# A change to a kernel

A Trainium2 kernel in Tile. Each change is traced through the code before it is run; then its result is given, and at the end why.

## The inputs

From the reference program:

~~~python
D_MODEL = 1024
BATCH = 1
SEQ = 2048
DEPTH = 1
DEC_BATCH = 8
DEC_SEQ = 16
PAST_LEN = 256
CHUNK = 64
MIX_WIDTH = D_MODEL
HG_WIDTH = MIX_WIDTH // 2
HG_HEAD_DIM = 128
HG_HEADS = HG_WIDTH // HG_HEAD_DIM
ATT_WIDTH = MIX_WIDTH - HG_WIDTH
ATT_HEAD_DIM = 64
ATT_HEADS = ATT_WIDTH // ATT_HEAD_DIM
LEFT_CHUNKS = 8
ATT_REACH = LEFT_CHUNKS * CHUNK
BAND = ATT_REACH + CHUNK
REL_CLIP = 128
N_REL = 2 * REL_CLIP + 1
D_FF = 4 * D_MODEL
IN_WIDTH = 4 * HG_WIDTH + 3 * ATT_WIDTH
SPLITS = [HG_WIDTH, 2 * HG_WIDTH, 3 * HG_WIDTH, 4 * HG_WIDTH,
          4 * HG_WIDTH + ATT_WIDTH, 4 * HG_WIDTH + 2 * ATT_WIDTH]
EPS = 1e-6
NEG = -1e30
kernel_name = 'hymba_hgrn2_chunkband_stream_step'
_drawn_inputs = setup_inputs
def setup_inputs(seed: int = 0) -> dict:
    key = jax.random.key(seed)
    ks = jax.random.split(key, 16)
    n = lambda k, shape, s: (jax.random.normal(k, shape, jnp.float32) * s)
    att_cache_len = min(ATT_REACH, PAST_LEN)
    return {
        'x_prompt': n(ks[0], (BATCH, SEQ, D_MODEL), 1.0),
        'x_sample': n(ks[1], (DEC_BATCH, DEC_SEQ, D_MODEL), 1.0),
        'state_hgrn': n(ks[2], (DEPTH, DEC_BATCH, HG_HEADS, HG_HEAD_DIM, HG_HEAD_DIM), 0.5),
        'cache_k': n(ks[3], (DEPTH, DEC_BATCH, att_cache_len, ATT_HEADS, ATT_HEAD_DIM), 1.0),
        'cache_v': n(ks[4], (DEPTH, DEC_BATCH, att_cache_len, ATT_HEADS, ATT_HEAD_DIM), 1.0),
        'lb_param': n(ks[5], (DEPTH, HG_WIDTH), 0.5),
        'norm1_g': 1.0 + n(ks[6], (DEPTH, D_MODEL), 0.1),
        'w_in': n(ks[7], (DEPTH, D_MODEL, IN_WIDTH), D_MODEL ** -0.5),
        'hg_norm_g': 1.0 + n(ks[8], (DEPTH, HG_WIDTH), 0.1),
        'rel_bias': n(ks[9], (DEPTH, ATT_HEADS, N_REL), 0.5),
        'att_norm_g': 1.0 + n(ks[10], (DEPTH, ATT_WIDTH), 0.1),
        'w_out': n(ks[11], (DEPTH, MIX_WIDTH, D_MODEL), MIX_WIDTH ** -0.5),
        'norm2_g': 1.0 + n(ks[12], (DEPTH, D_MODEL), 0.1),
        'w_up': n(ks[13], (DEPTH, D_MODEL, D_FF), D_MODEL ** -0.5),
        'w_down': n(ks[14], (DEPTH, D_FF, D_MODEL), 0.5 * D_FF ** -0.5),
        'final_norm_g': 1.0 + n(ks[15], (D_MODEL,), 0.1),
    }
def setup_inputs(seed=0):
    import zlib
    import numpy as np
    out = dict(_drawn_inputs(seed))
    spreads = {}
    factors = {}
    for name, (base, spread) in spreads.items():
        noise = np.random.default_rng([zlib.crc32(name.encode()), seed]).standard_normal(out[name].shape)
        drawn = base * np.exp(spread * noise) if base else spread * noise
        out[name] = __import__('jax').numpy.asarray(drawn.astype(out[name].dtype))
    for name, factor in factors.items():
        out[name] = (out[name] * factor).astype(out[name].dtype)
    return out
~~~

## The kernel

This version passes the check below. Parts that the changes do not touch are left out, as marked.

~~~python
from contextlib import ExitStack
import concourse.bass as bass
import concourse.tile as tile
from concourse import mybir
from concourse.masks import make_identity
from concourse._compat import with_exitstack
F32 = mybir.dt.float32
F32R = mybir.dt.float32r
BF16 = mybir.dt.bfloat16
U8 = mybir.dt.uint8
AF = mybir.ActivationFunctionType
ALU = mybir.AluOpType
PSUM = bass.MemoryType.PSUM
DRAM = bass.MemoryType.DRAM
P = 128
D = 1024
KT = D // P
NPT = 16
NTT = 17
HGH = 4
AH = 8
DFF = 4096
EPS = 1e-6
BIG = 1e30
WC = 256
GROUPS = [[0, 1, 16], [2, 3, 4], [5, 6, 7], [8, 9, 10], [11, 12, 13], [14, 15]]
GROUPS_M = [list(range(0, 5)), list(range(5, 11)), list(range(11, 17))]
TODO = [("p", 0), ("p", 1)]
for _g in range(2, len(GROUPS)):
    TODO += [("p", _g), ("o", range(3 * _g - 6, 3 * _g - 3))]
TODO.append(("o", range(12, 14)))
NV = 10
HN = KT * P * max(len(x) for x in GROUPS_M)
def splits(n):
    k = -(-n // 512)
    s = n // k
    return [(i * s, s) for i in range(k)]
LAG1, LAG = 18.0, 36.0
class Ctx:
    pass
def consts(c, pool):
    nc = c.nc
    c.ident = pool.tile([P, P], F32, name="ident")
    make_identity(nc, c.ident)
# ... lines 45 to 51 stand in the diff
    n = a.shape[-1]
    t = pool.tile([P, n], F32, name=name)
    c.nc.sync.dma_start(out=t, in_=a.broadcast_to([P, n]))
    return t
def gain_rows(c, t, a, ps_pool, tag):
    nc = c.nc
    n = a.shape[-1]
    nc.sync.dma_start(out=t[0:1, :], in_=a)
    def spread():
        for o in range(0, n, 512):
            ps = ps_pool.tile([P, 512], F32, tag=tag, name="grow_ps")
            nc.tensor.matmul(ps, c.ones[0:1, :], t[0:1, o:o + 512], start=True, stop=True)
            nc.scalar.copy(t[:, o:o + 512], ps)
    return spread
def rsq(c, ss, n, width, key="", r=None):
    nc = c.nc
    if r is None:
        r = c.small.tile([P, 8], F32, tag="r" + key, name="r", bufs=4)
    nc.gpsimd.tensor_scalar(out=r[:, :n], in0=ss, scalar1=1.0 / width, scalar2=EPS,
                            op0=ALU.mult, op1=ALU.add)
# ... lines 72 to 79 left out
def rows(c, prompt, sample, t):
    return prompt[t * P:(t + 1) * P, :] if t < NPT else sample
def transpose_split(c, src, hi, lo, col, nk=KT):
    nc = c.nc
    for k0 in range(0, nk, 4):
        ps = c.ps_tx.tile([P, 4, P], F32, tag=c.ps_tx_tag, name="tx")
# ... lines 86 to 95 left out
def weave(a, na, b, nb):
    done = [0.0, 0.0]
# ... lines 98 to 100 left out
    while any(live):
# ... lines 102 to 116 left out
        else:
            done[i] += w
            idle = 0
            yield w
def run(gen):
    for w in gen:
        assert w is not None
class HT:
    def __init__(self, c, tiles):
        self.c, self.tiles, self.next, self.ld = c, tiles, 0, []
        self.hi, self.lo = c.hT
    def ready(self):
        return True
    def pre(self, n=1):
        while n and len(self.ld) < len(self.tiles) and self.ready():
            self.ld.append(self.load(self.tiles[len(self.ld)]))
            n -= 1
    def add(self):
        j = self.next
        if j == len(self.tiles) or not self.ready():
            return
        self.next += 1
        self.pre(j + 1 - len(self.ld))
        self.put(self.ld[j], slice(j * P, (j + 1) * P))
# ... lines 141 to 154 stand in the diff
    def put(self, x, col):
        c, nc = self.c, self.c.nc
        xT, rb = x
        ps = c.ps_tx.tile([P, 4, P], F32, tag=c.ps_tx_tag, name="rT")[:, 0, :]
        nc.tensor.matmul(ps, rb, c.ident, start=True, stop=True)
        nc.vector.tensor_tensor(out=xT, in0=xT, in1=ps[:, None, :].broadcast_to([P, KT, P]), op=ALU.mult)
# ... lines 161 to 168 stand in the diff
    for t in list(tiles) + [None]:
        if x is not None:
            token_scale(c, last, x)
        if t is not None:
            last, x = t, c.xst.tile([P, D], F32, tag="x", name="x")
            c.nc.scalar.dma_start(out=x, in_=rows(c, c.x_prompt, c.x_sample, t))
        yield
class OT(HT):
    def __init__(self, c, tiles, ready=lambda: True):
        super().__init__(c, tiles)
        self.ready = ready
    def load(self, t):
        c = self.c
        og = c.xin.tile([P, D], F32, tag="x", name="og")
        c.nc.sync.dma_start(out=og, in_=c.og[t * P:(t + 1) * P, :])
        return og
    def put(self, og, col):
        transpose_split(self.c, og, self.hi, self.lo, col.start)
def wpools(c, s, bufs, raws, xs):
    c.xin = s.enter_context(c.tc.tile_pool(reuse_waits="tile", name="xin", bufs=xs))
    c.junk = s.enter_context(c.tc.tile_pool(reuse_waits="tile", name="junk", bufs=1))
    c.wraw = s.enter_context(c.tc.tile_pool(reuse_waits="tile", name="wraw", bufs=raws))
    c.wsp = s.enter_context(c.tc.tile_pool(reuse_waits="tile", name="wsp", bufs=bufs))
RAW, PIECE, NPIECE = 1024, 512, 8
class W:
    def __init__(self, c, w, ncol=WC, pool=None):
        nc = c.nc
        self.p = []
        self.kp = kp = PIECE // ncol
        for r0 in range(0, w.shape[1], RAW):
            raw = c.wraw.tile([P, RAW], F32, tag="wraw", name="wraw")
            nc.sync.dma_start(out=raw, in_=w[:, r0:r0 + RAW])
            for o in range(0, RAW, PIECE):
                self.p.append(tuple(x.rearrange("p (k c) -> p k c", k=kp)
                                    for x in wsplit(c, raw[:, o:o + PIECE], pool)))
    def hi(self, k, s):
# ... lines 205 to 248 stand in the diff
    for gi in range(len(GROUPS_M)):
        for i in range(DFF // 512):
            if not gi or (gi == len(GROUPS_M) - 1 and i == DFF // 512 - 1):
# ... lines 252 to 263 stand in the diff
        while at < len(srcs) and cur + used + srcs[at][0] <= NPIECE:
            ahead.append((srcs[at][0], srcs[at][1]()))
            used += srcs[at][0]
            at += 1
    ahead.append((srcs[0][0], srcs[0][1]()))
    used, at = srcs[0][0], 1
    yield None
    while ahead:
        n, w = ahead.pop(0)
# ... lines 273 to 275 left out
def mm3(c, ps, pairs, parts=1):
    nc = c.nc
    n = len(pairs)
    for i, (lh, ll, rh, rl) in enumerate(pairs):
        nc.tensor.matmul(ps, lh, rh, start=(i == 0), stop=False)
        nc.tensor.matmul(ps, lh, rl, start=False, stop=False)
        nc.tensor.matmul(ps, ll, rh, start=False, stop=(i == n - 1))
        if (i + 1) % (n // parts) == 0 and i + 1 < n:
            yield
PARTS = 2
Y1, Y2 = 1.7, 1.7
def proj_fm(c, w, hT, n, parts=PARTS):
    hi, lo = hT.hi, hT.lo
# ... lines 289 to 291 left out
            ps = c.ps_mm.tile([P, 512], F32, tag="mm", name="mm")[:, :cn]
# ... lines 293 to 296 left out
def proj_tm(c, w, hT, js, parts=PARTS):
    hi, lo = hT.hi, hT.lo
    full = slice(0, WC)
    for j in js:
        ts = slice(j * P, (j + 1) * P)
        ps = c.ps_mm.tile([P, 512], F32, tag="mm", name="mm")[:, :WC]
        for _ in mm3(c, ps, [(hi[:, k, ts], lo[:, k, ts], w.hi(k, full), w.lo(k, full)) for k in range(KT)], parts):
            yield j, None
        yield j, ps
def fm_cost(cs):
    return 0.01 * (cs.stop - cs.start) / PARTS
TM_COST = 2.6 / PARTS
def lower_bound(c, pool):
# ... lines 310 to 314 left out
    row = c.small.tile([P, P], F32, tag="rb", name="rb", bufs=3)[0:4, :]
    nc.sync.dma_start(out=row, in_=c.lb_param.rearrange("o (h p) -> (o h) p", p=P))
    ps = c.ps_tx.tile([P, 4, P], F32, tag=c.ps_tx_tag, name="lbT")[:, 0, :4]
    nc.tensor.transpose(ps, row, c.ident[0:4, 0:4])
# ... lines 319 to 321 left out
    nc.vector.tensor_tensor(out=a, in0=a, in1=mx, op=ALU.subtract)
    nc.scalar.activation(e, a, AF.Exp)
    nc.vector.reciprocal(a, e)
    nc.vector.tensor_tensor(out=e, in0=e, in1=a, op=ALU.mult)
    nc.vector.tensor_tensor(out=c.lb, in0=e, in1=e, op=ALU.subtract)
    nc.vector.tensor_scalar(out=c.lb1, in0=c.lb, scalar1=-1.0, scalar2=1.0, op0=ALU.mult, op1=ALU.add)
def hgrn_proj(c, gs, start):
    nc = c.nc
    hT = start
    GMAX = max(len(x) for x in GROUPS) * P
    flat = c.qf
    b = c.h0p.tile([P, HN], F32, tag="h_lo", name="bias")
    c.bias = b[:, :AH * 640].rearrange("p (h k) -> p h k", h=AH)
    c.oa = b[:, AH * 640:AH * 640 + D]
# ... lines 336 to 363 stand in the diff
                    for x in (2 * o, 2 * o + HGH * GMAX))
        for ch in range(2):
            w = next(c.ws)
            for f, cs, ps in proj_fm(c, w, hT, n):
                if ps is None:
                    yield fm_cost(cs)
# ... lines 370 to 376 stand in the diff
                yield fm_cost(cs)
        if 1 <= gi <= 4:
            att_bias(c, 2 * gi - 2, 2)
        for ch in range(2):
            w = next(c.ws)
            for f, cs, ps in proj_fm(c, w, hT, n):
# ... lines 383 to 407 stand in the diff
    c.hT0 = hT
def hgrn_tile(c, g, j, t, seq):
    nc = c.nc
    sample = t == NPT
    ts = slice(j * P, (j + 1) * P)
    q, f = g.q[:, :, ts], g.f[:, :, ts]
    top = 16 if sample else P
    qp = c.hw.tile([P, HGH, P], F32, tag="qp", name="qp")
    ks = c.hw.tile([P, HGH, P], F32, tag="ks", name="ks")
    tp = c.hw.tile([P, HGH * P], F32, tag="tp", name="tp")
    sc = c.hw.tile([P, HGH, P], F32, tag="sc", name="sc")
    nc.vector.tensor_tensor(out=qp, in0=q, in1=f, op=ALU.mult)
    nc.scalar.activation(ks, f, AF.Copy, bias=1.0, scale=-1.0)
    ps = c.ps_sc.tile([P, HGH, P], F32, tag=f"sc{seq % 2}", name="ps_sc")
    for h in range(HGH):
        nc.tensor.matmul(ps[:, h, :], ks[:, h, :], q[:, h, :], start=True, stop=True)
    nc.vector.tensor_tensor(out=sc, in0=ps, in1=c.ident[:, None, :].broadcast_to([P, HGH, P]), op=ALU.mult)
# ... lines 425 to 427 left out
        ps = c.ps_sc.tile([P, HGH, P], F32, tag=f"sc{seq % 2}", name="ps_sc")
# ... lines 429 to 462 left out
    v, gate = g.v[j], g.gate[j]
    ps = c.ps_st.tile([P, HGH, P], F32, tag="st", name="ps_kt")
# ... lines 465 to 468 left out
    po = c.ps_o.tile([P, HGH, P], F32, tag="o", name="ps_o")
    vv = v.rearrange("p (h d) -> p h d", h=HGH)
    if not sample:
        first = t == 0
# ... lines 473 to 511 left out
    ss = c.small.tile([P, 4], F32, tag="ss4", name="ss4", bufs=4)
    junk = c.junk.tile([P, P], BF16, tag="junkh", name="junk")
    for h in range(HGH):
        nc.scalar.activation(junk, po[:, h, :], AF.Square, accum_out=ss[:, h:h + 1])
    r = rsq(c, ss, 4, 128, "h")
    ob = c.ob.tile([P, 512], F32, tag="ob", name="ob")
    for h in range(HGH):
        hs = slice(h * P, (h + 1) * P)
        nc.vector.scalar_tensor_tensor(out=ob[:, hs], in0=po[:, h, :], scalar=r[:, h:h + 1], in1=gate[:, hs],
                                       op0=ALU.mult, op1=ALU.mult)
# ... lines 522 to 524 left out
def phase_hgrn(c):
    tc, nc = c.tc, c.nc
    with ExitStack() as s:
        def pool(name, bufs, **k):
            return s.enter_context(tc.tile_pool(reuse_waits="tile", name=name, bufs=bufs, **k))
        cp = pool("h_const", 1)
        c.xst = pool("h_xst", 1)
        c.smp = pool("h_smp", 1)
        c.sig = pool("h_sig", 2)
# ... lines 534 to 555 stand in the diff
        nc.sync.dma_start(out=mf, in_=c.m_lev)
        nc.vector.tensor_copy(c.lmask.rearrange("p l (h t) -> p l h t", h=HGH),
                              mf.rearrange("p (l t) -> p l t", l=5)[:, :, None, :].broadcast_to([P, 5, HGH, 64]))
        c.brow = cp.tile([P, 8], F32, name="brow")
        nc.sync.dma_start(out=c.brow, in_=c.m_row)
        c.qm = [cp.tile([P, 4 * 144], F32, name=f"qm{i}") for i in range(2)]
        for x in c.qm:
            nc.gpsimd.memset(x, 0.0)
        c.hgain = cp.tile([P, 512], F32, name="hgain")
        c.hgain_put = gain_rows(c, c.hgain, c.hg_g, c.ps_tx, c.ps_tx_tag)
        gs = [Ctx() for _ in GROUPS]
        for g in gs:
            g.ready = g.fq = False
        def turn(act):
            while True:
                idle = True
                for x in list(act):
                    w = next(x, 0)
# ... lines 574 to 576 left out
                    if w is not None:
# ... lines 578 to 608 left out
def att_group(c, g, tiles):
    nc = c.nc
    tiles = [t for t in tiles if t < NPT]
    oT = c.ob.tile([P, 3, 4, P], F32, tag="oT", name="oT", bufs=1)
    rs = [c.small.tile([P, AH], F32, tag=f"rsum{j}", name="rs") for j in range(len(tiles))]
    for ft in range(4):
        while g.nk <= ft or (ft >= 2 and not g.nv):
            yield None
        poT = c.ps_po.tile([P, 4, P], F32, tag="po", name="ps_oT")
        q, ql = g.q[ft]
        for j, i in enumerate(tiles):
            nk = min(i, 4) + 1
            Wn = nk * P
            k0 = 512 + j * P + P - Wn
# ... lines 623 to 626 left out
            Ss = [c.ps_s.tile([P, 2, 512], F32, tag="S", name="S") for _ in range(2)]
# ... lines 628 to 668 left out
        ps = c.ps_po.tile([P, 4, P], F32, tag="po", name="tr")
# ... lines 670 to 679 left out
    g.fin = True
def att_sample(c, qbd, kraw, vs):
# ... lines 682 to 687 left out
    for b in range(8):
# ... lines 689 to 693 left out
        S = c.ps_smp.tile([P, 512], F32, tag="sp", name="S")
# ... lines 695 to 711 left out
        ps = c.ps_smp.tile([P, 4, P], F32, tag="sp", name="tr")
# ... lines 713 to 717 left out
        po = c.ps_smp.tile([P, 4, P], F32, tag="sp", name="ps_os")[:, :, :32]
# ... lines 719 to 726 left out
    for ft in range(4):
        po = c.ps_smp.tile([P, 8, 32], F32, tag="sp", name="ps_on")
# ... lines 729 to 733 left out
    ps = c.ps_smp.tile([P, 4, P], F32, tag="sp", name="tr")
    for ft in range(4):
        nc.tensor.transpose(ps[:, ft, :], oT[:, ft, :], c.ident)
    o = c.smp.tile([P, 512], F32, tag="oa", name="oa")
    nc.scalar.copy(o, ps.rearrange("p a b -> p (a b)"))
    att_finish(c, o, NPT)
def att_proj(c, gs):
    todo = TODO
    fin = {t: gs[g] for g, ts in enumerate(GROUPS) for t in ts}
# ... lines 743 to 747 left out
    hT, vt = c.hT0, c.vt
    for i, (kind, g) in enumerate(todo):
        nxt = src(i + 1)
        last = i == len(todo) - 1
# ... lines 752 to 755 left out
        hT = nxt
def out_group(c, oT, nxt, pool=None):
    nc = c.nc
    for ch in range(D // WC):
        w = W(c, c.w_out[ch], pool=pool) if pool else next(c.ws)
        cs = slice(ch * WC, (ch + 1) * WC)
# ... lines 762 to 774 left out
    for _, ps in proj_tm(c, w, oT, [j]):
# ... lines 776 to 787 left out
        for _, ps in proj_tm(c, w, hT, [j]):
# ... lines 789 to 791 left out
def att_proj_group(c, gs, gi, vt, hT, nxt):
    nc = c.nc
    GMAX = max(len(x) for x in GROUPS) * P
    g = gs[gi]
    tiles = GROUPS[gi]
# ... lines 797 to 805 left out
    for ch in range(2):
        w = next(c.ws)
        for f, cs, ps in proj_fm(c, w, hT, n):
# ... lines 809 to 823 left out
    for ch in range(2):
        w = next(c.ws)
        for f, cs, ps in proj_fm(c, w, hT, n):
# ... lines 827 to 830 left out
            raw = c.krp.tile([P, GMAX], F32, tag="kraw", name="kraw")[:, :n]
# ... lines 832 to 855 left out
        for _, ps in proj_tm(c, w, hT, [j]):
# ... lines 857 to 867 left out
def phase_att(c):
    tc, nc = c.tc, c.nc
    GMAX = max(len(x) for x in GROUPS) * P
    with ExitStack() as s:
        def pool(name, bufs, **k):
            return s.enter_context(tc.tile_pool(reuse_waits="tile", name=name, bufs=bufs, **k))
# ... lines 874 to 881 left out
        c.ps_mm = pool("a_psmm", 3, space=PSUM)
        c.ps_po = pool("a_pspo", 1, space=PSUM)
        c.ps_tx, c.ps_tx_tag = c.ps_mm, "mm"
# ... lines 885 to 891 left out
        gs = [Ctx() for _ in GROUPS]
# ... lines 893 to 899 left out
def h_tiles(pool, g):
    g.hi, g.lo = (pool.tile([P, HN], F32R, tag=x, name=x).rearrange("p (k n) -> p k n", k=KT)
                  for x in ("h_hi", "h_lo"))
def prepare(c, tiles, g, ready=None, g2=None):
# ... lines 904 to 917 left out
def sample_mixer(c):
    tc, nc = c.tc, c.nc
    with ExitStack() as s:
        c.smp = s.enter_context(tc.tile_pool(reuse_waits="tile", name="s_smp", bufs=1))
# ... lines 922 to 935 left out
    with ExitStack() as s:
        op = s.enter_context(tc.tile_pool(reuse_waits="tile", name="s_oT", bufs=1))
# ... lines 938 to 940 left out
        o.hi, o.lo = (op.tile([P, KT, 3 * P], F32R, name="sT_" + x) for x in ("hi", "lo"))
# ... lines 942 to 945 left out
def prepare_away(c, pool, tiles, hd):
    nc = c.nc
    hd = [x.rearrange("p (k n) -> p k n", k=KT) for x in hd]
    for j, t in enumerate(tiles):
# ... lines 950 to 952 left out
        for k0 in range(0, KT, 4):
            ps = c.ps_tx.tile([P, 4, P], F32, tag=c.ps_tx_tag, name="tx")
            for k in range(4):
                nc.tensor.transpose(ps[:, k, :], x2[:, (k0 + k) * P:(k0 + k + 1) * P], c.ident)
            hi = pool.tile([P, 4, P], F32R, tag="sthi", name="sthi")
            lo = pool.tile([P, 4, P], F32R, tag="stlo", name="stlo")
            nc.scalar.copy(hi, ps)
            nc.vector.tensor_tensor(out=lo, in0=ps, in1=hi.bitcast(F32), op=ALU.subtract)
            for d, x in zip(hd, (hi, lo)):
                nc.sync.dma_start(out=d[:, k0:k0 + 4, j * P:(j + 1) * P], in_=x.bitcast(F32))
        yield 1.0
def fetch(c, g, hd):
    h_tiles(c.h0p, g)
    for k in range(KT):
        for d, x in zip(hd, (g.hi, g.lo)):
            c.nc.sync.dma_start(out=x.bitcast(F32)[:, k, :], in_=d.rearrange("p (k n) -> p k n", k=KT)[:, k, :])
def phase_mlp(c):
    tc, nc = c.tc, c.nc
    GMAX = max(len(g) for g in GROUPS_M) * P
    HALF = GMAX // 2
    full = slice(0, 512)
    top = ExitStack()
    base = top.enter_context(ExitStack())
    def pool(s, name, bufs, **k):
        return s.enter_context(tc.tile_pool(reuse_waits="tile", name=name, bufs=bufs, **k))
    cp = pool(base, "m_const", 1)
    c.ps_mm = pool(base, "m_psmm", 4, space=PSUM)
    c.ps_tx, c.ps_tx_tag = pool(base, "m_pstx", 2, space=PSUM), "tx"
# ... lines 981 to 987 stand in the diff
    def up(wu, g, n, dst, use=None):
        for f, cs, ps in proj_fm(c, wu, g, n, 1):
            u = dst(f, cs)
            nc.scalar.activation(u, ps, AF.Relu)
# ... lines 992 to 1000 stand in the diff
        if then:
            then()
        wd = next(c.ws)
        for j, y in enumerate(ys()):
            for dc, w in enumerate(wd):
                ps = c.ps_mm.tile([P, 512], F32, tag="mm", name="mm")
                list(mm3(c, ps, [at(k, j) + (w.hi(k, full), w.lo(k, full)) for k in range(2)]))
                ysl = y[:, dc * 512:(dc + 1) * 512]
                nc.vector.tensor_tensor(out=ysl, in0=ps, in1=ysl, op=ALU.add)
            yield j
    def group0(g, tiles, nxt):
# ... lines 1012 to 1017 stand in the diff
            def dst(f, cs):
                if not f and not cs.start:
                    st["h"], st["l"] = (pu.tile([P, 2, GMAX], F32R, tag=x, name=x) for x in ("uh", "ul"))
                return pu2.tile([P, 384], F32, tag="u2", name="u2")[:, :cs.stop - cs.start]
            def usplit(f, cs, u):
                h = st["h"][:, f, cs]
                nc.scalar.copy(h, u)
                nc.vector.tensor_tensor(out=st["l"][:, f, cs], in0=u, in1=h.bitcast(F32), op=ALU.subtract)
            def at(k, j):
                ts = slice(j * P, (j + 1) * P)
                return st["h"][:, k, ts], st["l"][:, k, ts]
            def get():
                if not ys:
                    for t in tiles:
                        y = py.tile([P, D], F32, tag="y", name="y")
                        nc.sync.dma_start(out=y, in_=c.x1[t * P:(t + 1) * P, :])
                        ys.append(y)
# ... lines 1035 to 1049 stand in the diff
            NF = DFF // 512
            for g, tiles, nxt in gs:
                last = g is gs[-1][0]
                e0, e1, e2 = ([pe.tile([P, 1024], F32, tag=f"e{i}{j}", name=f"e{i}") for j in range(3)] for i in range(3))
                e3 = [pe.tile([P, 512], F32, tag=f"e3{j}", name="e3") for j in range(3)]
                L, R = slice(0, 512), slice(512, 1024)
                acc = [[x[:, y] for x in e] for e, y in
                       ((e0, L), (e2, L), (e1, R), (e3, L), (e2, R), (e1, L), (e0, R))]
                def usplit(u):
                    h = po.tile([P, 2, HALF], F32R, tag="uh", name="uh")
                    l = po.tile([P, 2, HALF], F32R, tag="ul", name="ul")
                    nc.scalar.copy(h, u)
                    nc.vector.tensor_tensor(out=l, in0=u, in1=h.bitcast(F32), op=ALU.subtract)
                    return h, l
                def step(i):
                    a = [[pa.tile([P, 2, HALF], F32, tag=f"a{t}{k}", name="a") for k in range(2)] for t in range(2)]
                    ops = []
                    def use(f, cs, u):
                        if f and not cs.start:
                            ops.append(usplit(a[0][kh]))
                    for kh in range(2):
                        up(next(c.ws), g, GMAX, lambda f, cs: a[cs.start // HALF][kh][:, f, :], use)
                    if i == NF - 1 and nxt:
                        nxt()
                    def comb(out, p, q, op):
                        nc.gpsimd.tensor_tensor(out=out, in0=p, in1=q, op=op)
                    comb(a[0][0], a[0][0], a[1][0], ALU.subtract)
                    comb(a[1][0], a[1][0], a[1][1], ALU.add)
                    ops.append(usplit(a[1][0]))
                    def after(p):
                        if p == 0:
                            ops.append(usplit(a[1][1]))
                        elif p == 1:
                            ops.append(usplit(a[0][0]))
                            comb(a[1][1], a[1][1], a[0][0], ALU.subtract)
                        elif p == 2:
                            ops.append(usplit(a[1][1]))
                            comb(a[0][1], a[0][1], a[1][1], ALU.subtract)
                        elif p == 3:
                            ops.append(usplit(a[0][1]))
                    for p in range(7):
                        w = next(c.ws)
                        h, l = ops[p]
                        for j in range(3):
                            ts = slice(j * P, (j + 1) * P)
                            ps = c.ps_mm.tile([P, 512], F32, tag="mm", name="mm")
                            list(mm3(c, ps, [(h[:, k, ts], l[:, k, ts], w.hi(k, full), w.lo(k, full))
                                             for k in range(2)]))
                            if i:
                                nc.vector.tensor_tensor(out=acc[p][j], in0=ps, in1=acc[p][j], op=ALU.add)
# ... lines 1100 to 1129 stand in the diff
                def use(f, cs, u):
                    if f:
                        st[cs.start // HALF] = usplit(a0[cs.start // HALF])
                def at(k, j):
                    h, l = st[j // 3]
                    ts = slice((j % 3) * P, (j % 3 + 1) * P)
                    return h[:, k, ts], l[:, k, ts]
                for fc in range(2):
                    a0 = [pa.tile([P, 2, HALF], F32, tag=f"a{t}0", name="a") for t in range(2)]
                    for j in plain(g, tiles, lambda: ys, dst, use, at):
                        if fc:
                            if pend:
                                finish(*pend.pop())
                            pend.append((tiles[j], ys[j]))
                    yield 1.0
                finish(*pend.pop())
    h1, h2 = Ctx(), Ctx()
    def side():
        yield from sample_mixer(c)
        with ExitStack() as s:
            yield from prepare_away(c, pool(s, "m_st0", 2), GROUPS_M[1], c.hd[0])
    with base:
        run(weave(group0(c.h0, GROUPS_M[0], lambda: fetch(c, h1, c.hd[0])), 16.0, side(), 26.0))
        w = wino([(h1, GROUPS_M[1], lambda: fetch(c, h2, c.hd[1])), (h2, GROUPS_M[2], None)])
        sp = next(w)
        run(weave(w, 32.0, prepare_away(c, sp, GROUPS_M[2], c.hd[1]), 16.0))
@with_exitstack
def hymba_kernel(ctx, tc, x_prompt, x_sample, state_hgrn, cache_k, cache_v, lb_param, norm1_g, w_in,
                 hg_norm_g, bias_p, bias_s, att_norm_g, w_out, norm2_g, w_up, w_down, final_norm_g,
# ... lines 1159 to 1162 left out
    c.x_prompt, c.x_sample, c.state_in = x_prompt, x_sample, state_hgrn
    c.cache_k, c.cache_v, c.lb_param, c.w_in = cache_k, cache_v, lb_param, w_in
    c.hg_g, c.bias_p, c.bias_s, c.att_g, c.w_out = hg_norm_g, bias_p, bias_s, att_norm_g, w_out
    c.norm2_g, c.w_up, c.w_down, c.final_g, c.xT = norm2_g, w_up, w_down, final_norm_g, x_T
    c.m_lev, c.m_row = m_lev, m_row
    c.y_p, c.y_s, c.o_sp, c.o_kp, c.o_vp, c.o_ss, c.o_ks, c.o_vs = y_p, y_s, o_sp, o_kp, o_vp, o_ss, o_ks, o_vs
    def pool(name, bufs, **k):
        return ctx.enter_context(tc.tile_pool(reuse_waits="tile", name=name, bufs=bufs, **k))
    const = pool("const", 1)
    dram = pool("dram", 1, space=DRAM)
    c.small = pool("small", 2)
    consts(c, const)
    c.og = dram.tile([NTT * P, D], F32, name="og") if dbg is None else dbg
    c.x1 = dram.tile([NTT * P, D], F32, name="x1")
# ... lines 1177 to 1182 stand in the diff
    c.g1 = const.tile([P, KT], F32, name="g1")
    tc.nc.sync.dma_start(out=c.g1, in_=norm1_g)
    wpools(c, ctx, NPIECE, 2, 3)
    c.vt = {}
    with ExitStack() as s:
        c.vp0 = s.enter_context(tc.tile_pool(reuse_waits="tile", name="v0", bufs=3))
        hTp = s.enter_context(tc.tile_pool(reuse_waits="tile", name="hT", bufs=1))
        n = max(len(x) for x in GROUPS) * P
        c.hT = [hTp.tile([P, KT, n], F32R, name="hT_" + x) for x in ("hi", "lo")]
# ... lines 1192 to 1197 left out
_OUTS = [(2048, 1024), (128, 1024), (4, 128, 128), (512, 512), (512, 512),
         (8, 4, 128, 128), (512, 128), (128, 512)]
def _layout(inp):
    import numpy as np
    f = lambda a, *s: np.ascontiguousarray(np.asarray(a)).reshape(*s)
    rb = f(inp["rel_bias"], 8, 257)
    e = np.ascontiguousarray(np.concatenate([np.repeat(rb[:, :1], 511, axis=1), rb[:, :256]], axis=1))
    cut = lambda a, n: f(f(a, 8, 128, n, 256).transpose(2, 1, 0, 3), n, 128, 2048)
    xa = np.concatenate([f(inp["x_prompt"], 2048, 1024), f(inp["x_sample"], 128, 1024)])
# ... lines 1207 to 1232 left out
def kernel(**inputs):
# ... lines 1234 to 1238 left out
    for name, a in _layout(inputs):
        arrays["in_" + name] = a
        args.append(nc.dram_tensor("in_" + name, a.shape, mybir.dt.from_np(a.dtype), kind="ExternalInput").ap())
    for i, shape in enumerate(_OUTS):
        args.append(nc.dram_tensor(f"out_{i}", shape, F32, kind="ExternalOutput").ap())
# ... lines 1244 to 1246 left out
    y_p, y_s, sp, kp, vp, ss, ks, vs = (r[f"out_{i}"] for i in range(len(_OUTS)))
# ... lines 1248 to 1250 left out
~~~

## The check

Each version is built for the chip and then run in the instruction-level simulator with its race detector on. The run must end, and the outputs must be finite and agree with the reference within bounds. A version can fail by a data race, a semaphore race, a deadlock, NaN or inf, wrong values, a read of memory that it has not written, or a refusal by the build. The simulator fills memory that was never written with NaN and refuses most reads of bytes that still belong to an earlier tile. Tile gives a tile its slot at its first write; tiles of one tag take their slots in the order in which the code first writes them, while other ready work may be reordered; a deadlock over slots is found when the kernel is built.

## Change 1, to the kernel above

~~~diff
--- before.py
+++ after.py
@@ -45,7 +45,6 @@
     c.ones = pool.tile([P, P], F32, name="ones")
     nc.gpsimd.memset(c.ones, 1.0)
     c.r1 = pool.tile([P, NTT], F32, name="r1")
-    c.r1_known = set()
     c.mhalf = pool.tile([P, 8], F32, name="mhalf")
     nc.gpsimd.memset(c.mhalf, -0.5)
 def gain_tile(c, pool, name, a):
@@ -141,14 +140,10 @@
         self.pre()
     def load(self, t):
         c, nc = self.c, self.c.nc
-        first = t not in c.r1_known
-        if first:
-            token_scale(c, t, c.xfirst[t])
         xT = c.xin.tile([P, D], F32, tag="x", name="xT")
         nc.sync.dma_start(out=xT, in_=c.xT[t])
         xT = xT.rearrange("p (k t) -> p k t", k=KT)
-        eng = nc.vector if first and t != NPT else nc.gpsimd
-        eng.tensor_tensor(out=xT, in0=xT, in1=c.g1[:, :, None].broadcast_to([P, KT, P]), op=ALU.mult)
+        nc.gpsimd.tensor_tensor(out=xT, in0=xT, in1=c.g1[:, :, None].broadcast_to([P, KT, P]), op=ALU.mult)
         rb = c.small.tile([P, P], F32, tag="rb", name="rb", bufs=3)
         nc.scalar.activation(rb, c.ones, AF.Copy, scale=c.r1[:, t:t + 1])
         return xT, rb
@@ -161,8 +156,35 @@
         h = self.hi[:, :, col]
         nc.scalar.copy(h, xT)
         nc.vector.tensor_tensor(out=self.lo[:, :, col], in0=xT, in1=h.bitcast(F32), op=ALU.subtract)
+class RawHT(HT):
+    def load(self, t):
+        c = self.c
+        xT = c.xin.tile([P, D], F32, tag="x", name="xT")
+        c.nc.sync.dma_start(out=xT, in_=c.xT[t])
+        return xT.rearrange("p (k t) -> p k t", k=KT)
+    def put(self, xT, col):
+        c, nc = self.c, self.c.nc
+        for k in (slice(0, 4), slice(4, 8)):
+            x = xT[:, k, :]
+            nc.vector.tensor_tensor(out=x, in0=x, in1=c.g1[:, k, None].broadcast_to([P, 4, P]), op=ALU.mult)
+            h = self.hi[:, k, col]
+            nc.scalar.copy(h, x)
+            nc.vector.tensor_tensor(out=self.lo[:, k, col], in0=x, in1=h.bitcast(F32), op=ALU.subtract)
+    def put_next(self):
+        j = self.next
+        self.next += 1
+        self.put(self.ld[j], slice(j * P, (j + 1) * P))
+    def scale_rows(self, out):
+        c, nc = self.c, self.c.nc
+        n = len(self.tiles)
+        ps = c.ps_tx.tile([P, 4, P], F32, tag=c.ps_tx_tag, name="rT")
+        for j, t in enumerate(self.tiles):
+            rb = c.small.tile([P, P], F32, tag="rb", name="rb", bufs=3)
+            nc.scalar.activation(rb, c.ones, AF.Copy, scale=c.r1[:, t:t + 1])
+            nc.tensor.matmul(ps[:, j, :], rb, c.ident, start=True, stop=True)
+        self.rows = out
+        nc.scalar.copy(out.rearrange("p (a b) -> p a b", b=P), ps[:, :n, :])
 def token_scale(c, t, x):
-    c.r1_known.add(t)
     rsq(c, sumsq(c, x, D), 1, D, r=c.r1[:, t:t + 1])
 def token_scales(c, tiles):
     x = None
@@ -205,44 +227,66 @@
         return self.p[k // self.kp][0][:, k % self.kp, s]
     def lo(self, k, s):
         return self.p[k // self.kp][1][:, k % self.kp, s]
-class Down:
-    def __init__(self, c, i):
-        self.c = c
+class Quarters:
+    def __init__(self, c, pool, i, k):
+        self.c, self.pool, self.i = c, pool, i
+        self.ks = slice(k * PIECE, (k + 1) * PIECE)
         self.b = []
         for a in range(2):
             for b in range(2):
-                raw = c.wq.tile([P, 1024], F32, tag=f"b{a}{b}", name="wq")
-                c.nc.sync.dma_start(out=raw, in_=c.w_down[2 * i + a, b])
+                raw = pool.tile([P, PIECE], F32, tag=f"b{a}{b}", name="bq")
+                c.nc.gpsimd.dma_start(out=raw, in_=c.w_down[2 * i + a, b][:, self.ks])
                 self.b.append(raw)
-    def sub(self, out, x, y):
-        self.c.nc.gpsimd.tensor_tensor(out=self.b[out], in0=self.b[x], in1=self.b[y], op=ALU.subtract)
-    def parts(self, i):
-        if i == 2:
-            self.sub(0, 1, 0)
-        elif i == 3:
-            self.sub(0, 3, 0)
-            self.sub(2, 0, 2)
-        elif i == 4:
-            self.sub(1, 3, 1)
-        return WS(self.c, self.b[(0, 2, 0, 2, 1, 0, 3)[i]])
+    def sums(self):
+        b = self.b
+        for o, x, y in ((0, 1, 0), (1, 3, 1), (3, 3, 0), (2, 3, 2)):
+            self.c.nc.gpsimd.tensor_tensor(out=b[o], in0=b[x], in1=b[y], op=ALU.subtract)
+    def away(self):
+        for n, x in enumerate((0, 3, 1, 2)):
+            for d, y in zip(self.c.td[self.i][n], wsplit(self.c, self.b[x], self.pool)):
+                self.c.nc.gpsimd.dma_start(out=d[:, self.ks], in_=y.bitcast(F32))
 def wsplit(c, rw, pool=None):
     nc = c.nc
     hi = (pool or c.wsp).tile([P, PIECE], F32R, tag="whi", name="whi")
     lo = (pool or c.wsp).tile([P, PIECE], F32R, tag="wlo", name="wlo")
-    nc.scalar.copy(hi, rw)
-    nc.vector.tensor_tensor(out=lo, in0=rw, in1=hi.bitcast(F32), op=ALU.subtract)
+    h, l = hi, lo
+    if len(rw.shape) == 3:
+        h, l = (x.rearrange("p (c n) -> p c n", c=2) for x in (hi, lo))
+    nc.scalar.copy(h, rw)
+    nc.vector.tensor_tensor(out=l, in0=rw, in1=h.bitcast(F32), op=ALU.subtract)
     return hi, lo
-class WS(W):
-    def __init__(self, c, raw):
+class WT(W):
+    def __init__(self, c, d):
         self.kp = 1
-        self.p = [tuple(x.rearrange("p (k c) -> p k c", k=1) for x in wsplit(c, raw[:, o:o + PIECE]))
-                  for o in range(0, 1024, PIECE)]
+        self.p = []
+        for o in range(0, 1024, PIECE):
+            hi = c.wsp.tile([P, PIECE], F32R, tag="whi", name="whi")
+            lo = c.wsp.tile([P, PIECE], F32R, tag="wlo", name="wlo")
+            for x, y in zip((hi, lo), d):
+                c.nc.sync.dma_start(out=x.bitcast(F32), in_=y[:, o:o + PIECE])
+            self.p.append(tuple(x.rearrange("p (k c) -> p k c", k=1) for x in (hi, lo)))
+class W2(W):
+    def __init__(self, c, w, half):
+        self.kp = 1
+        self.p = []
+        for k0 in range(4 * half, 4 * half + 4, 2):
+            raw = c.wraw.tile([P, RAW], F32, tag="wraw", name="wraw")
+            c.nc.sync.dma_start(out=raw.rearrange("p (c x) -> p c x", c=2),
+                                in_=w[:, :, k0 * WC:(k0 + 2) * WC].rearrange("c p x -> p c x"))
+            r = raw.rearrange("p (c k n) -> p c k n", c=2, k=2)
+            for k in range(2):
+                self.p.append(tuple(x.rearrange("p (k c) -> p k c", k=1) for x in wsplit(c, r[:, :, k, :])))
+W512 = slice(0, 512)
 def wseq(c):
     def one(*a):
         return 4, lambda: W(c, *a)
     def two(fc):
         return 4, lambda: [W(c, c.w_down[fc, 0], 512), W(c, c.w_down[fc, 1], 512)]
-    srcs = [one(c.w_in[i]) for _ in GROUPS for i in (4, 2, 3, 0, 1, 5, 6, 7)]
+    def wide(b, half):
+        return 4, lambda: W2(c, c.w_in[b:b + 2], half)
+    srcs = []
+    for _ in GROUPS:
+        srcs += [wide(4, 0), wide(4, 1)] + [one(c.w_in[i]) for i in (2, 3, 0, 1)] + [wide(6, 0), wide(6, 1)]
     for kind, _ in TODO:
         srcs += [one(c.w_in[i]) for i in (12, 8, 9, 10, 11, 13)] if kind == "p" else \
             [one(c.w_out[i]) for i in range(D // WC)]
@@ -252,12 +296,12 @@
                 for fc in (2 * i, 2 * i + 1):
                     srcs += [one(c.w_up[fc]), two(fc)]
             else:
-                d = {}
-                def first(i=i, d=d):
-                    d[0] = Down(c, i)
-                    return d[0].parts(0)
-                srcs += [one(c.w_up[2 * i]), one(c.w_up[2 * i + 1]), (2, first)]
-                srcs += [(2, lambda x=x, d=d: d[0].parts(x)) for x in range(1, 7)]
+                srcs += [one(c.w_up[2 * i]), one(c.w_up[2 * i + 1])]
+                for x in ((0, 0), (1, 0), 0, 3, 2, 1, (1, 1)):
+                    if isinstance(x, tuple):
+                        srcs.append((2, lambda a=2 * i + x[0], b=x[1]: W(c, c.w_down[a, b], 512)))
+                    else:
+                        srcs.append((2, lambda i=i, x=x: WT(c, c.td[i][x])))
     ahead, used, at = [], 0, 0
     def fill(cur):
         nonlocal at, used
@@ -336,28 +380,45 @@
     for gi, g in enumerate(gs):
         tiles = GROUPS[gi]
         n = len(tiles) * P
-        nxt = None
         g.v = [c.hv.tile([P, 512], F32, tag="v", name="v") for _ in tiles]
-        def tok(w, dst, ch, sig, done, pre=None):
-            for j in range(len(tiles)):
-                if pre:
-                    pre()
-                for _, ps in proj_tm(c, w, hT, [j]):
-                    if ps is None:
+        def r1(j):
+            return c.r1[:, tiles[j]:tiles[j] + 1]
+        def tok(dst, sig, done, pre=None):
+            pss = []
+            for half in range(2):
+                w = next(c.ws)
+                for j in range(len(tiles)):
+                    if not half:
+                        if pre:
+                            pre()
+                        pss.append(c.ps_mm.tile([P, 512], F32, tag="mm", name="mm"))
+                    ps = pss[j]
+                    ts = slice(j * P, (j + 1) * P)
+                    for k in range(4):
+                        kk = 4 * half + k
+                        hi, lo = hT.hi[:, kk, ts], hT.lo[:, kk, ts]
+                        nc.tensor.matmul(ps, hi, w.hi(k, W512), start=(kk == 0), stop=False)
+                        nc.tensor.matmul(ps, hi, w.lo(k, W512), start=False, stop=False)
+                        nc.tensor.matmul(ps, lo, w.hi(k, W512), start=False, stop=(kk == KT - 1))
+                        if k == 1 or (k == 3 and not half):
+                            yield TM_COST
+                    if half:
+                        if sig:
+                            sg = c.sig.tile([P, 512], F32, tag="sig", name="sig")
+                            nc.scalar.activation(sg, ps, AF.Sigmoid, scale=1.0 if gi else r1(j))
+                            nc.gpsimd.tensor_tensor(out=sg, in0=sg, in1=c.hgain, op=ALU.mult)
+                            if gi:
+                                nc.vector.tensor_tensor(out=dst[j], in0=ps, in1=sg, op=ALU.mult)
+                            else:
+                                nc.vector.scalar_tensor_tensor(out=dst[j], in0=ps, scalar=r1(j), in1=sg,
+                                                               op0=ALU.mult, op1=ALU.mult)
+                        else:
+                            nc.scalar.activation(dst[j], ps, AF.Copy, scale=1.0 if gi else r1(j))
                         yield TM_COST
-                        continue
-                    d = dst[j][:, ch * WC:(ch + 1) * WC]
-                    if sig:
-                        sg = c.sig.tile([P, 512], F32, tag="sig", name="sig")[:, :WC]
-                        nc.scalar.activation(sg, ps, AF.Sigmoid)
-                        nc.gpsimd.tensor_tensor(out=sg, in0=sg, in1=c.hgain[:, ch * WC:(ch + 1) * WC], op=ALU.mult)
-                        nc.vector.tensor_tensor(out=d, in0=ps, in1=sg, op=ALU.mult)
-                    else:
-                        nc.scalar.copy(d, ps)
-                    yield TM_COST
-                done.append(j)
-        w = next(c.ws)
-        yield from tok(w, g.v, 0, False, [], pre=hT.add)
+                        done.append(j)
+        yield from tok(g.v, False, [], pre=hT.add)
+        if not gi:
+            hT.scale_rows(c.oa[:, :n])
         scales = token_scales(c, GROUPS[gi + 1] if gi + 1 < len(gs) else [])
         o = 4 * GMAX * (gi % 2)
         g.q, g.f = (flat[:, x:x + HGH * GMAX].rearrange("p (h n) -> p h n", h=HGH)[:, :, :n]
@@ -370,7 +431,11 @@
                     continue
                 h = ch * 2 + f
                 sg = c.sig.tile([P, 512], F32, tag="sig", name="sig")[:, :cs.stop - cs.start]
-                nc.scalar.activation(sg, ps, AF.Sigmoid)
+                if gi:
+                    nc.scalar.activation(sg, ps, AF.Sigmoid)
+                else:
+                    nc.vector.tensor_tensor(out=sg, in0=ps, in1=hT.rows[:, cs], op=ALU.mult)
+                    nc.scalar.activation(sg, sg, AF.Sigmoid)
                 nc.vector.tensor_scalar(out=g.f[:, h, cs], in0=sg, scalar1=c.lb1[:, h:h + 1],
                                         scalar2=c.lb[:, h:h + 1], op0=ALU.mult, op1=ALU.add)
                 next(scales, None)
@@ -383,25 +448,23 @@
                 if ps is None:
                     yield fm_cost(cs)
                     continue
-                nc.scalar.copy(g.q[:, ch * 2 + f, cs], ps)
+                if gi:
+                    nc.scalar.copy(g.q[:, ch * 2 + f, cs], ps)
+                else:
+                    nc.vector.tensor_tensor(out=g.q[:, ch * 2 + f, cs], in0=ps, in1=hT.rows[:, cs], op=ALU.mult)
                 next(scales, None)
                 yield fm_cost(cs)
         g.fq = True
         if not gi:
             c.hgain_put()
-        w = next(c.ws)
-        yield from tok(w, g.v, 1, False, [])
         g.gate = [c.hv.tile([P, 512], F32, tag="gate", name="gate") for _ in tiles]
-        for ch in range(2):
-            w = next(c.ws)
-            if ch:
-                nxt = HT(c, GROUPS[(gi + 1) % len(gs)])
-            fin = []
-            for cost in tok(w, g.gate, ch, True, fin):
-                if nxt and len(fin) > nxt.next:
-                    nxt.add()
-                    cost += 0.5
-                yield cost
+        nxt = HT(c, GROUPS[(gi + 1) % len(gs)])
+        fin = []
+        for cost in tok(g.gate, True, fin):
+            if len(fin) > nxt.next:
+                nxt.add()
+                cost += 0.5
+            yield cost
         g.ready = True
         hT = nxt
     yield from att_v(c, c.vt, GROUPS[0], hT)
@@ -534,22 +597,26 @@
         c.hv = pool("h_v", 7)
         c.hw = pool("h_work", 2)
         c.ob = pool("h_ob", 1)
-        c.ps_mm = pool("h_psmm", 2, space=PSUM)
-        c.ps_tx, c.ps_tx_tag = pool("h_pstr", 2, space=PSUM), "tx"
+        c.ps_mm = pool("h_psmm", 3, space=PSUM)
+        c.ps_tx, c.ps_tx_tag = pool("h_pstr", 1, space=PSUM), "tx"
         c.ps_sc = pool("h_pssc", 1, space=PSUM)
         c.ps_o = pool("h_pso", 1, space=PSUM)
         c.ps_st = pool("h_psst", 1, space=PSUM)
         c.state = cp.tile([P, HGH, P], F32, name="state")
         c.qf = c.h0p.tile([P, HN], F32, tag="h_hi", name="qf")
-        c.xfirst = {}
+        hT = RawHT(c, GROUPS[0])
+        hT.pre()
+        hT.put_next()
+        next(c.ws)
+        x = {}
         for j, t in enumerate(GROUPS[0]):
-            c.xfirst[t] = c.qf[:, j * D:(j + 1) * D]
-            nc.scalar.dma_start(out=c.xfirst[t], in_=rows(c, c.x_prompt, c.x_sample, t))
-        hT = HT(c, GROUPS[0])
-        hT.add()
-        next(c.ws)
-        hT.add()
-        hT.add()
+            x[t] = c.qf[:, j * D:(j + 1) * D]
+            nc.sync.dma_start(out=x[t], in_=rows(c, c.x_prompt, c.x_sample, t))
+            hT.pre()
+        for t in GROUPS[0]:
+            token_scale(c, t, x[t])
+            if hT.next < len(hT.tiles):
+                hT.put_next()
         lower_bound(c, cp)
         c.lmask = cp.tile([P, 5, HGH * 64], U8, name="lmask")
         mf = c.xst.tile([P, D], F32, tag="x", name="mf")[:, :5 * 64]
@@ -981,7 +1048,7 @@
     c.ps_smp = pool(base, "m_pssmp", 2, space=PSUM)
     c.g2 = gain_tile(c, cp, "g2", c.norm2_g)
     gf = gain_tile(c, cp, "gf", c.final_g)
-    pend = []
+    pend, later = [], []
     def finish(t, y):
         norm_rows(c, y, gf, y, "y")
         nc.sync.dma_start(out=rows(c, c.y_p, c.y_s, t), in_=y)
@@ -992,9 +1059,8 @@
             nc.vector.scalar_tensor_tensor(out=u, in0=ps, scalar=0.0, in1=u, op0=ALU.max, op1=ALU.mult)
             if use:
                 use(f, cs, u)
-            for x in pend[:2]:
-                finish(*x)
-            del pend[:2]
+            for x in later.pop(0) if later else ():
+                x()
     def plain(g, tiles, ys, dst, usplit, at, then=None):
         n = len(tiles) * P
         up(next(c.ws), g, n, dst, usplit)
@@ -1012,6 +1078,7 @@
         with ExitStack() as s:
             pu = pool(s, "m_u", 1)
             pu2 = pool(s, "m_u2", 2)
+            pq = pool(s, "m_q", 1)
             py = pool(s, "m_y", len(tiles))
             st = {}
             ys = []
@@ -1035,15 +1102,20 @@
                 return ys
             NF = DFF // WC
             for fc in range(NF):
-                for j in plain(g, tiles, get, dst, usplit, at, nxt if fc == NF - 1 else None):
+                q = Quarters(c, pq, fc // 2, fc % 2)
+                def then():
                     if fc == NF - 1:
-                        pend.append((tiles[j], ys[j]))
+                        nxt()
+                    q.sums()
+                for j in plain(g, tiles, get, dst, usplit, at, then):
+                    pass
+                q.away()
                 yield 1.0
+            later.extend([lambda t=t, y=y: finish(t, y)] for t, y in zip(tiles, ys))
     def wino(gs):
         with ExitStack() as s:
             pa = pool(s, "m_a", 1)
-            po = pool(s, "m_op", 3)
-            c.wq = pool(s, "m_wq", 1)
+            po = pool(s, "m_op", 4)
             sp = pool(s, "m_st", 1)
             pe = pool(s, "m_acc", 1)
             yield sp
@@ -1100,30 +1172,38 @@
                             else:
                                 nc.scalar.copy(acc[p][j], ps)
                         after(p)
-                def collect():
-                    ys = [None] * 6
-                    for j in range(3):
-                        x1 = []
-                        for t in (tiles[j], tiles[j + 3]):
-                            x1.append(c.xin.tile([P, D], F32, tag="x", name="xr"))
-                            nc.sync.dma_start(out=x1[-1], in_=c.x1[t * P:(t + 1) * P, :])
-                        p1, p2, p5, p4, p7, p6, p3 = (acc[p][j] for p in range(7))
-                        for o, q in ((p6, p1), (p5, p6), (p1, p2), (p3, p5)):
-                            nc.gpsimd.tensor_tensor(out=o, in0=o, in1=q, op=ALU.add)
-                        v = e1[j].rearrange("p (a b) -> p a b", a=2)
-                        nc.gpsimd.tensor_tensor(out=v, in0=v, in1=p7[:, None, :].broadcast_to([P, 2, 512]), op=ALU.add)
-                        nc.gpsimd.tensor_tensor(out=p6, in0=p6, in1=p4, op=ALU.subtract)
-                        for k, y in enumerate((e0[j], e1[j])):
-                            nc.vector.tensor_tensor(out=y, in0=y, in1=x1[k], op=ALU.add)
-                            ys[j + 3 * k] = y
-                    return ys
+                ys = [None] * 6
+                x1 = [None] * 6
+                def add(out, p, q, op=ALU.add, eng=nc.gpsimd):
+                    eng.tensor_tensor(out=out, in0=p, in1=q, op=op)
+                def sums(j):
+                    p1, p2, p5, p4, p7, p6, p3 = (acc[p][j] for p in range(7))
+                    add(p6, p6, p1)
+                    add(p5, p5, p6)
+                    add(p1, p1, p2)
+                    add(p3, p3, p5)
+                    add(p6, p6, p4, ALU.subtract)
+                    for t in (j, j + 3):
+                        x1[t] = c.xin.tile([P, D], F32, tag="x", name="xr")
+                        nc.sync.dma_start(out=x1[t], in_=c.x1[tiles[t] * P:(tiles[t] + 1) * P, :])
+                def close(j):
+                    p7 = acc[4][j]
+                    v = e1[j].rearrange("p (a b) -> p a b", a=2)
+                    add(v, v, p7[:, None, :].broadcast_to([P, 2, 512]), eng=nc.vector)
+                    for t, y in ((j, e0[j]), (j + 3, e1[j])):
+                        ys[t] = y if last else x1[t]
+                        add(ys[t], y, x1[t], eng=nc.vector)
+                def leave(j):
+                    for t in (j, j + 3):
+                        finish(tiles[t], ys[t])
                 for i in range(NF - last):
                     step(i)
                     yield 2.0
-                ys = collect()
+                S, C, F = ([lambda f=f, j=j: f(j) for j in range(3)] for f in (sums, close, leave))
                 if not last:
-                    pend.extend(zip(tiles, ys))
+                    later.extend([[S[0]], [], [C[0], S[1]], [F[0]], [C[1], S[2]], [F[1]], [C[2]], [F[2]]])
                     continue
+                later.extend([[S[0]], [S[1], C[0]], [S[2], C[1]], [C[2]]])
                 st = {}
                 def dst(f, cs):
                     return a0[cs.start // HALF][:, f, :]
@@ -1177,6 +1257,8 @@
     c.sq, c.sk = (dram.tile([4, P, P], F32, name=x) for x in ("sq", "sk"))
     c.sv = dram.tile([P, 512], F32, name="sv")
     c.hd = [[dram.tile([P, HN], F32, name=f"hd{i}{x}") for x in ("hi", "lo")] for i in range(2)]
+    c.td = [[[dram.tile([P, 1024], F32, name=f"t{i}{n}{x}") for x in ("hi", "lo")] for n in range(4)]
+            for i in range(DFF // 512)]
     c.ws = wseq(c)
     c.h0 = Ctx()
     c.h0p = pool("m_h0", 1)
~~~

### Trace

1. The diff, in order.
 - `consts` and `HT.load`: `r1_known` and `xfirst` go; the gain multiply is always on gpsimd.
 - `RawHT`: loads raw xT for group 0 (xin tag "x", 3 slots); `scale_rows` writes `c.oa[:, :384]` through one ps_tx bank.
 - `Quarters`, `WT`, `W2`, 3-D `wsplit`: tags b00..b11 and whi/wlo in a new pool, DRAM tiles `c.td`, the wraw and wsp tags.
 - `wseq`: wide halves for v and gate; the wino weight order.
 - `hgrn_proj.tok`: three open "mm" banks, 512 columns each.
 - `phase_hgrn`: ps_mm 2→3, ps_tx 2→1, new start-up order.
 - `phase_mlp`: `pend` draining becomes `later`, a list of closures popped in `up`; m_op 3→4, m_wq gone, m_q added; `collect` becomes `sums`/`close`/`leave`.

2. PSUM in hgrn. Banks: mm 3, tx 1, sc0 and sc1 2, o 1, st 1, total 8. Each `pss[j]` is [P,512] F32, one whole bank. Do interleaved groups clear each other's bits? `start=(kk == 0)` clears only its own bank (the Trainium skill: `first_mm` clears the 2 KiB bank on the quadrants written), and the three groups lie in three banks. The matmul with kk=7 and lo stops the group. Evacuation follows per j, so each bank is freed in order.

3. Weight order in hgrn. Consumers per group: `tok(g.v)` takes two, f two, q two, `tok(g.gate)` two. The sources are wide(4,0), wide(4,1), 2, 3, 0, 1, wide(6,0), wide(6,1), which match. In `W2`, half 1 has k0 = 4, 6; raw is (c=2, x=512), viewed as (c, k, n=256); `r[:, :, k, :]` is [P,2,256], written to a piece viewed as (c n). Each piece is one k with 512 columns, and four pieces equal the declared cost 4. `w.hi(k, W512)` with kp=1 takes piece k, and `kk = 4*half + k` picks the matching hT row block.

4. RawHT start-up. `pre` loads tile 0 and `put_next` uses ld[0]; the loop calls `pre` three times, loading 1 and 2 and then nothing. The second loop puts 1 and 2, then finds next = 3 and stops. Three xin slots suffice. `c.g1` is loaded before the phase. The unscaled hT is corrected later: v and gate by `r1(j)` per token partition, f and q by `hT.rows`. `rb.T @ ident` gives out[i,j] = r1[j], the broadcast needed. `c.oa` starts at 5120 and holds 1024 columns of HN = 6144, so 384 fit. `scale_rows` runs before the f loop reads it. The x rows occupy qf 0..3071, the same bytes as g.f and g.q of group 0; Tile orders the later writes after the square sums.

5. Next hT within gate. `fin` grows after the last yield of tile j, so `nxt.add` first runs in the middle of tile 1 and writes column block 0, whose last read (half 1, j=0) has been issued. Tile 2 triggers block 1. Block 2 is added by `pre=hT.add` of the next v pass. The single hT buffer is never overwritten early.

6. Strassen weights. With b0..b3 = B11, B12, B21, B22, `sums` gives b0 = B12-B11, b1 = B22-B12, b3 = B22-B12+B11 = T, b2 = T-B21. `away` stores td 0..3 as b0, b3, b1, b2. The sequence `((0, 0), (1, 0), 0, 3, 2, 1, (1, 1))` yields B11, B21, B12-B11, T-B21, B22-B12, T, B22. The removed `Down.parts` gave the same seven in the same order. The halves k = 0, 1 come from fc%2 and i = fc//2 covers 0..7. Writes to td for all i precede the wino loads of td in code order, so the reads have a writer. F32R is only bitcast for the DMA, so no cast is asked of any queue.

7. Pool m_q. Do its single whi/wlo slots close a cycle? ACT's copy n waits for the gpsimd DMA out of n-1, which was issued before; the next loads into b00.. wait for those splits. The chain only points backwards. Its 12 KiB stand beside side-phase pools whose sizes are left out, so no total can be formed.

8. `later` after group 0. `[lambda t=t, y=y: finish(t, y)]` binds t and y as defaults. Five entries are popped one per `up` trip. In wino n = 768, `splits` gives two pieces of 384, two f values, two kh: 8 trips in step 0. The five finishes run there, on the right tiles. A new wino tile over the memory of a y waits for that y, and `finish` needs no wino tile, so this closes.

9. `later` after wino group h1. Eight entries are appended: `[S[0]], [], [C[0], S[1]], [F[0]], ...`, then `continue`. The lambdas bind `f=f, j=j`, so the function and j are fixed. What do the functions themselves read? `sums` uses `acc` and `tiles`; `close` uses `acc`, `e0`, `e1`, `ys`, `x1`, `last`; `leave` uses `tiles`, `ys`. None are defaults. They are locals of the single generator call `wino`, read through its cells when the function runs.

10. When do they run? For h1 nothing calls `up` after the extend. The loop proceeds to h2: `for g, tiles, nxt in gs` rebinds `tiles` to GROUPS_M[2], `last` becomes True, `e0, e1, e2 = ...` and `e3` make new tiles, `acc` is rebuilt from them, and `ys` and `x1` are fresh lists. Only then does `step(0)` call `up`, whose first trip executes `later.pop(0)`, i.e. h1's `sums(0)`. Its `acc` is now h2's list.

11. First instruction: `add(p6, p6, p1)` with p6 = `acc[5][0]`, the left half of the new e1[0], and p1 = `acc[0][0]`, the left half of the new e0[0]. Who wrote them? The write meant to fill h2's acc first is `nc.scalar.copy(acc[p][j], ps)` in step 0, inside `for p in range(7)`, which stands after both `up` calls and so after all eight pops. No write before this `add` exists: the h1 sums were written into the h1 tiles of the same tags in pool m_acc with bufs 1. The instruction therefore reads new tiles with no first write, over bytes still holding h1's accumulators. The removed `collect()` ran immediately, before rebinding, and had no such gap.

12. Further effects of the same cause: `leave` would store to h2's token rows and h1's results would never be finished, giving wrong values too. For h2 itself, the four later entries run within its own tail, where the names still fit.

13. Weighing. Steps 2 to 8 close. The late-bound `acc` in step 11 is met on every schedule, since it is fixed when the Python code emits instructions. The first symptom is a read of tiles never written, with bytes of the h1 accumulators beneath; wrong rows would come only afterwards. NaN or a build complaint are other possible faces of the same read. Forecast: failure by an unwritten read.

Verdict before the run: it reads memory that it has not written, or goes out of bounds (chance of passing: 4 in 100).

### Result

The version read memory that it had not written, or went out of bounds.

~~~text
RuntimeError: Attempt to read data for sbuf tensor e1_24610 (id: 3527) accessed memory that's potentially conflicting with
  - e1_20178 (line 1125, id: 2898)
~~~

## Trying a fix

Steps 9 to 11 found this. The tile read is e1_24610 (id 3527), h2's new `e1`; the earlier tile beneath is e1_20178, whose line 1125 and id 2898 are h1's. A repair can bind `acc`, `tiles`, `e0`, `e1`, `x1`, `ys` and `last` per group at definition.

~~~diff
--- before.py
+++ after.py
@@ -1177,5 +1177,5 @@
                 def add(out, p, q, op=ALU.add, eng=nc.gpsimd):
                     eng.tensor_tensor(out=out, in0=p, in1=q, op=op)
-                def sums(j):
+                def sums(j, acc=acc, x1=x1, tiles=tiles):
                     p1, p2, p5, p4, p7, p6, p3 = (acc[p][j] for p in range(7))
                     add(p6, p6, p1)
@@ -1187,5 +1187,5 @@
                         x1[t] = c.xin.tile([P, D], F32, tag="x", name="xr")
                         nc.sync.dma_start(out=x1[t], in_=c.x1[tiles[t] * P:(tiles[t] + 1) * P, :])
-                def close(j):
+                def close(j, acc=acc, e0=e0, e1=e1, x1=x1, ys=ys, last=last):
                     p7 = acc[4][j]
                     v = e1[j].rearrange("p (a b) -> p a b", a=2)
@@ -1194,5 +1194,5 @@
                         ys[t] = y if last else x1[t]
                         add(ys[t], y, x1[t], eng=nc.vector)
-                def leave(j):
+                def leave(j, tiles=tiles, ys=ys):
                     for t in (j, j + 3):
                         finish(tiles[t], ys[t])
~~~

Defaults are taken when each group's functions are made, so the deferred h1 calls use h1's accumulators, rows and lists. All eight entries run in the eight `up` trips of h2's `step(0)`, before the new `e` tiles are first written. Three "x" slots serve up to four pending loads: the fourth waits for `leave(0)`, which needs no later load. The remaining risk is a cycle through left-out users of `xin`, or wrong values hidden so far. Chance of passing: 86 in 100.

The patched version passed the check.

The run confirms that the default arguments suffice in the simulator; the patched version was not run on a chip. The patch cures the fault: h1's deferred calls reach h1's own tiles, rows and lists. It gives up no part of the change, adds no order beyond those data dependences, and needs no second place, since group 0's lambdas already bind `t` and `y`. The three signatures were not tested one by one.

## Why change 1 failed

The deciding rule has two parts. Python looks up an enclosing function's variable when the inner function runs, while a default argument is fixed at definition. The check then refuses most reads of bytes that still belong to an earlier tile, this one among them. Before the change `collect()` ran at once, before the next trip rebound anything. A chip would be harmed too (not run): `leave` would use h2's `tiles`, so the code would never store h1's rows.

The trace in hindsight. Steps 9 to 11 decided the case and hold. Step 9's list for `sums` leaves out `x1`, which `sums` also takes from the `wino` call; the patched version binds it with the others. The recounts hold: 8 PSUM banks, 12 KiB in m_q, the seven Strassen operands, 2·2·2 = 8 trips in step 0. Step 12's wrong rows and unfinished h1 results follow from the code and were not run. Step 8's closing words hold wherever the pools lie, although group 0's pools close before the finishes run: Tile makes the first write of a later tile wait for the last use of the tiles written earlier on its bytes. The patched version keeps that arrangement and passed. Step 7 formed no space total because side-pool sizes are left out; the build accepted the layout.

To carry over. When a change defers work into closures that run in a later loop trip, list every variable their bodies read and check which are rebound before the call; binding the loop index alone does not fix the tiles that the called function reads.
